# Scratch-tile pools split between GLA/attention and merge/MLP temporaries, with the first GLA head's gates and projections issued earlier in the LRU loop

A Trainium2 kernel in Tile, reviewed for correctness before it was run.

## The reference

~~~python
import jax, jax.numpy as jnp
from jax import lax
import numpy as np
D_MODEL = 1024
BATCH = 1
SEQ = 256
DEPTH = 2
CTX_LEN = 256
GRID_W = 64
NORM_EPS = 1e-6
LRU_WIDTH = D_MODEL
LRU_BLOCKS = 16
LRU_BLOCK_W = LRU_WIDTH // LRU_BLOCKS
CONV_WIDTH = 4
RGLRU_C = 8.0
GLA_HEADS = 4
GLA_DK = D_MODEL // 2 // GLA_HEADS
GLA_DV = D_MODEL // GLA_HEADS
GLA_GATE_RANK = 16
GLA_TAU = 16.0
GLA_CHUNK = 64
ATT_HEADS = 8
ATT_KV_HEADS = 2
ATT_GROUP = ATT_HEADS // ATT_KV_HEADS
HEAD_DIM = 128
Q_BLOCK = 128
ROPE_THETA = 10000.0
ROPE_AXIS_DIM = HEAD_DIM // 2
D_FF = 4 * D_MODEL
N_BRANCHES = 3
BRANCH_WIDTH = D_MODEL
PROJ_WIDTHS = (LRU_WIDTH, LRU_WIDTH,
               GLA_HEADS * GLA_DK, GLA_HEADS * GLA_DK, GLA_HEADS * GLA_DV, GLA_HEADS * GLA_DV, 2 * GLA_GATE_RANK,
               ATT_HEADS * HEAD_DIM, ATT_KV_HEADS * HEAD_DIM, ATT_KV_HEADS * HEAD_DIM,
               N_BRANCHES * D_MODEL)
PROJ_SPLITS = tuple(sum(PROJ_WIDTHS[:i + 1]) for i in range(len(PROJ_WIDTHS) - 1))
D_PROJ = sum(PROJ_WIDTHS)
kernel_name = 'hybrid_rglru_gla_gqa_diffusion_trunk'
def rms_norm(x, g):
    xf = x.astype(jnp.float32)
    y = xf * lax.rsqrt(jnp.mean(xf * xf, axis=-1, keepdims=True) + NORM_EPS)
    return (y * g.astype(jnp.float32)).astype(x.dtype)
def modulate(x, g, shift, scale):
    return rms_norm(x, g) * (1 + scale) + shift
def centred_dwconv(x, w, b):
    y = lax.conv_general_dilated(x, w[:, None, :].astype(x.dtype), window_strides=(1,),
                                 padding=[((CONV_WIDTH - 1) // 2, CONV_WIDTH // 2)],
                                 dimension_numbers=('NWC', 'WIO', 'NWC'),
                                 feature_group_count=x.shape[-1])
    return y + b
def linear_scan(a, u, h0, reverse):
    def combine(e1, e2):
        a1, b1 = e1
        a2, b2 = e2
        return a1 * a2, a2 * b1 + b2
    a_cum, b_cum = lax.associative_scan(combine, (a, u), reverse=reverse, axis=1)
    return a_cum * h0[:, None, :] + b_cum
def rglru_coeffs(xc, a_w, a_b, x_w, x_b, lam):
    bn, n, w = xc.shape
    xh = xc.reshape(bn, n, LRU_BLOCKS, LRU_BLOCK_W)
    r = jax.nn.sigmoid(jnp.einsum('bnhi,hij->bnhj', xh, a_w).reshape(bn, n, w) + a_b).astype(jnp.float32)
    i = jax.nn.sigmoid(jnp.einsum('bnhi,hij->bnhj', xh, x_w).reshape(bn, n, w) + x_b)
    log_a = -RGLRU_C * r * jax.nn.softplus(-lam.astype(jnp.float32))
    a = jnp.exp(log_a)
    u = jnp.sqrt(-jnp.expm1(2.0 * log_a)) * (i * xc).astype(jnp.float32)
    return a, u
def rglru_branch(x_lat, y_lat, x_ctx, y_ctx, conv_w, conv_b, a_w, a_b, x_w, x_b, lam, ctx_out):
    xc_lat = centred_dwconv(x_lat, conv_w, conv_b)
    xc_ctx = centred_dwconv(x_ctx, conv_w, conv_b)
    bn, _, w = xc_ctx.shape
    h_lat = []
    h_ctx = []
    for d in range(2):
        rev = d == 1
        a_c, u_c = rglru_coeffs(xc_ctx, a_w[d], a_b[d], x_w[d], x_b[d], lam[d])
        hc = linear_scan(a_c, u_c, jnp.zeros((bn, w), jnp.float32), rev)
        h_end = hc[:, 0] if rev else hc[:, -1]
        a_l, u_l = rglru_coeffs(xc_lat, a_w[d], a_b[d], x_w[d], x_b[d], lam[d])
        h_lat.append(linear_scan(a_l, u_l, h_end, rev))
        h_ctx.append(hc)
    out_lat = ((h_lat[0] + h_lat[1]) * jax.nn.gelu(y_lat.astype(jnp.float32))).astype(x_lat.dtype)
    out_ctx = None
    if ctx_out:
        out_ctx = ((h_ctx[0] + h_ctx[1]) * jax.nn.gelu(y_ctx.astype(jnp.float32))).astype(x_ctx.dtype)
    return out_lat, out_ctx
def gla_chunked(q, k, v, g, s0, with_output):
    bn, n, h, dk = q.shape
    dv = v.shape[-1]
    nc = n // GLA_CHUNK
    def chunks(t):
        return t.reshape(bn, nc, GLA_CHUNK, h, t.shape[-1]).transpose(1, 0, 3, 2, 4)
    qc, kc, vc, gc = chunks(q), chunks(k), chunks(v), chunks(g)
    b = jnp.cumsum(gc, axis=3)
    b_last = b[:, :, :, -1:, :]
    u = jnp.einsum('nbhcd,nbhce->nbhde', kc * jnp.exp(b_last - b), vc)
    decay = jnp.exp(b_last[:, :, :, 0, :])
    def step(s, inp):
        dec, uu = inp
        return dec[..., None] * s + uu, s
    s_final, s_prev = lax.scan(step, s0, (decay, u))
    if not with_output:
        return None, s_final
    b_mid = b[:, :, :, GLA_CHUNK // 2 - 1:GLA_CHUNK // 2, :]
    scores = jnp.einsum('nbhid,nbhjd->nbhij', qc * jnp.exp(b - b_mid), kc * jnp.exp(b_mid - b))
    mask = jnp.tril(jnp.ones((GLA_CHUNK, GLA_CHUNK), dtype=bool))
    scores = jnp.where(mask, scores, 0.0)
    o = (jnp.einsum('nbhij,nbhje->nbhie', scores, vc)
         + jnp.einsum('nbhid,nbhde->nbhie', qc * jnp.exp(b), s_prev))
    return o.transpose(1, 0, 3, 2, 4).reshape(bn, n, h, dv), s_final
def gla_branch(q_lat, k_lat, v_lat, r_lat, z_lat, q_ctx, k_ctx, v_ctx, r_ctx, z_ctx,
               gate_w, gate_b, norm_g, ctx_out):
    def heads(q, k, v):
        bn, n, _ = q.shape
        qh = q.astype(jnp.float32).reshape(bn, n, GLA_HEADS, GLA_DK) * (GLA_DK ** -0.5)
        kh = k.astype(jnp.float32).reshape(bn, n, GLA_HEADS, GLA_DK)
        vh = v.astype(jnp.float32).reshape(bn, n, GLA_HEADS, GLA_DV)
        return qh, kh, vh
    def log_gate(z, d):
        bn, n, _ = z.shape
        zz = z[..., d * GLA_GATE_RANK:(d + 1) * GLA_GATE_RANK] @ gate_w[d] + gate_b[d]
        return (jax.nn.log_sigmoid(zz.astype(jnp.float32)) / GLA_TAU).reshape(bn, n, GLA_HEADS, GLA_DK)
    ql, kl, vl = heads(q_lat, k_lat, v_lat)
    qc, kc, vc = heads(q_ctx, k_ctx, v_ctx)
    bn = q_ctx.shape[0]
    s_zero = jnp.zeros((bn, GLA_HEADS, GLA_DK, GLA_DV), jnp.float32)
    o_lat = []
    o_ctx = []
    for d in range(2):
        gl, gcx = log_gate(z_lat, d), log_gate(z_ctx, d)
        lat_in = (ql, kl, vl, gl)
        ctx_in = (qc, kc, vc, gcx)
        if d == 1:
            lat_in = tuple(jnp.flip(t, axis=1) for t in lat_in)
            ctx_in = tuple(jnp.flip(t, axis=1) for t in ctx_in)
        oc, s_c = gla_chunked(*ctx_in, s_zero, ctx_out)
        ol, _ = gla_chunked(*lat_in, s_c, True)
        if d == 1:
            ol = jnp.flip(ol, axis=1)
            oc = jnp.flip(oc, axis=1) if ctx_out else None
        o_lat.append(ol)
        o_ctx.append(oc)
    def finish(o, r):
        bn_, n_ = o.shape[0], o.shape[1]
        on = rms_norm(o, norm_g).reshape(bn_, n_, GLA_HEADS * GLA_DV)
        return (on * jax.nn.silu(r.astype(jnp.float32))).astype(r.dtype)
    out_lat = finish(o_lat[0] + o_lat[1], r_lat)
    out_ctx = finish(o_ctx[0] + o_ctx[1], r_ctx) if ctx_out else None
    return out_lat, out_ctx
def rope_rotate(x, ang):
    half = x.shape[-1] // 2
    cos = jnp.cos(ang)[None, :, None, :]
    sin = jnp.sin(ang)[None, :, None, :]
    xf = x.astype(jnp.float32)
    x1, x2 = xf[..., :half], xf[..., half:]
    return jnp.concatenate([x1 * cos - x2 * sin, x2 * cos + x1 * sin], axis=-1).astype(x.dtype)
def axial_rope(x, ang_r, ang_c):
    return jnp.concatenate([rope_rotate(x[..., :ROPE_AXIS_DIM], ang_r),
                            rope_rotate(x[..., ROPE_AXIS_DIM:], ang_c)], axis=-1)
def gqa_attend(q, k, v):
    s = jnp.einsum('bqhgd,bkhd->bhgqk', q, k).astype(jnp.float32) * (HEAD_DIM ** -0.5)
    p = jax.nn.softmax(s, axis=-1)
    return jnp.einsum('bhgqk,bkhd->bqhgd', p.astype(v.dtype), v)
def gqa_branch(q_lat, k_lat, v_lat, q_ctx, k_ctx, v_ctx, q_norm_g, k_norm_g, ang_r, ang_c, ctx_out):
    bn, n, _ = q_lat.shape
    l = q_ctx.shape[1]
    def heads(t, h):
        return t.reshape(t.shape[0], t.shape[1], h, HEAD_DIM)
    ql = axial_rope(rms_norm(heads(q_lat, ATT_HEADS), q_norm_g), ang_r, ang_c)
    kl = axial_rope(rms_norm(heads(k_lat, ATT_KV_HEADS), k_norm_g), ang_r, ang_c)
    kc = rms_norm(heads(k_ctx, ATT_KV_HEADS), k_norm_g)
    vc = heads(v_ctx, ATT_KV_HEADS)
    k_all = jnp.concatenate([kc, kl], axis=1)
    v_all = jnp.concatenate([vc, heads(v_lat, ATT_KV_HEADS)], axis=1)
    nb = n // Q_BLOCK
    qb = ql.reshape(bn, nb, Q_BLOCK, ATT_KV_HEADS, ATT_GROUP, HEAD_DIM).transpose(1, 0, 2, 3, 4, 5)
    ob = lax.map(lambda blk: gqa_attend(blk, k_all, v_all), qb)
    out_lat = ob.transpose(1, 0, 2, 3, 4, 5).reshape(bn, n, ATT_HEADS * HEAD_DIM)
    out_ctx = None
    if ctx_out:
        qc = rms_norm(heads(q_ctx, ATT_HEADS), q_norm_g).reshape(bn, l, ATT_KV_HEADS, ATT_GROUP, HEAD_DIM)
        out_ctx = gqa_attend(qc, kc, vc).reshape(bn, l, ATT_HEADS * HEAD_DIM)
    return out_lat, out_ctx
def merge_branches(y_lru, y_gla, y_att, gate_logits, w_branch, w_out):
    g = jax.nn.sigmoid(gate_logits.astype(jnp.float32)).astype(y_lru.dtype)
    g1, g2, g3 = jnp.split(g, N_BRANCHES, axis=-1)
    m = g1 * (y_lru @ w_branch[0]) + g2 * (y_gla @ w_branch[1]) + g3 * (y_att @ w_branch[2])
    return m @ w_out
def squared_relu_mlp(h, w1, w2):
    return jnp.square(jax.nn.relu(h @ w1)) @ w2
def trunk_layer(x, x_ctx, c_silu, cc_silu, mod_w, mod_b, norm1_g, norm2_g, w_in,
                conv_w, conv_b, lru_a_w, lru_a_b, lru_x_w, lru_x_b, lru_lambda,
                gla_gate_w, gla_gate_b, gla_norm_g, q_norm_g, k_norm_g,
                w_branch, w_out, mlp_w1, mlp_w2, ang_r, ang_c, ctx_out):
    sh1, sc1, ga1, sh2, sc2, ga2 = jnp.split((c_silu @ mod_w + mod_b)[:, None, :], 6, axis=-1)
    sh1c, sc1c, ga1c, sh2c, sc2c, ga2c = jnp.split(cc_silu @ mod_w + mod_b, 6, axis=-1)
    h = modulate(x, norm1_g, sh1, sc1)
    hc = modulate(x_ctx, norm1_g, sh1c, sc1c)
    lx, ly, gq, gk, gv, gr, gz, aq, ak, av, bg = jnp.split(h @ w_in, PROJ_SPLITS, axis=-1)
    lxc, lyc, gqc, gkc, gvc, grc, gzc, aqc, akc, avc, bgc = jnp.split(hc @ w_in, PROJ_SPLITS, axis=-1)
    y1, y1c = rglru_branch(lx, ly, lxc, lyc, conv_w, conv_b, lru_a_w, lru_a_b, lru_x_w, lru_x_b,
                           lru_lambda, ctx_out)
    y2, y2c = gla_branch(gq, gk, gv, gr, gz, gqc, gkc, gvc, grc, gzc, gla_gate_w, gla_gate_b,
                         gla_norm_g, ctx_out)
    y3, y3c = gqa_branch(aq, ak, av, aqc, akc, avc, q_norm_g, k_norm_g, ang_r, ang_c, ctx_out)
    x = x + ga1 * merge_branches(y1, y2, y3, bg, w_branch, w_out)
    x = x + ga2 * squared_relu_mlp(modulate(x, norm2_g, sh2, sc2), mlp_w1, mlp_w2)
    if not ctx_out:
        return x, None
    x_ctx = x_ctx + ga1c * merge_branches(y1c, y2c, y3c, bgc, w_branch, w_out)
    x_ctx = x_ctx + ga2c * squared_relu_mlp(modulate(x_ctx, norm2_g, sh2c, sc2c), mlp_w1, mlp_w2)
    return x, x_ctx
def setup_inputs(seed: int = 0) -> dict:
    key = jax.random.key(seed)
    ks = jax.random.split(key, 32)
    f32 = jnp.float32
    nrm = lambda k, shape, s: jax.random.normal(k, shape, f32) * s
    a8 = jax.random.uniform(ks[14], (DEPTH, 2, LRU_WIDTH), f32, minval=0.9, maxval=0.999)
    s_lam = a8 ** (1.0 / RGLRU_C)
    lru_lambda = jnp.log(s_lam) - jnp.log1p(-s_lam)
    return {
        'x': nrm(ks[0], (BATCH, SEQ, D_MODEL), 1.0),
        'c': nrm(ks[1], (BATCH, D_MODEL), 1.0),
        'ctx': nrm(ks[2], (BATCH, CTX_LEN, D_MODEL), 1.0),
        'c_ctx': nrm(ks[3], (D_MODEL,), 1.0),
        'mod_w': nrm(ks[4], (DEPTH, D_MODEL, 6 * D_MODEL), 0.5 * D_MODEL ** -0.5),
        'mod_b': nrm(ks[5], (DEPTH, 6 * D_MODEL), 0.01),
        'norm1_g': 1.0 + nrm(ks[6], (DEPTH, D_MODEL), 0.02),
        'norm2_g': 1.0 + nrm(ks[7], (DEPTH, D_MODEL), 0.02),
        'w_in': nrm(ks[8], (DEPTH, D_MODEL, D_PROJ), D_MODEL ** -0.5),
        'conv_w': nrm(ks[9], (DEPTH, CONV_WIDTH, LRU_WIDTH), CONV_WIDTH ** -0.5),
        'conv_b': nrm(ks[10], (DEPTH, LRU_WIDTH), 0.01),
        'lru_a_w': nrm(ks[11], (DEPTH, 2, LRU_BLOCKS, LRU_BLOCK_W, LRU_BLOCK_W), LRU_BLOCK_W ** -0.5),
        'lru_a_b': nrm(ks[12], (DEPTH, 2, LRU_WIDTH), 0.01),
        'lru_x_w': nrm(ks[13], (DEPTH, 2, LRU_BLOCKS, LRU_BLOCK_W, LRU_BLOCK_W), LRU_BLOCK_W ** -0.5),
        'lru_x_b': nrm(ks[15], (DEPTH, 2, LRU_WIDTH), 0.01),
        'lru_lambda': lru_lambda,
        'gla_gate_w': nrm(ks[16], (DEPTH, 2, GLA_GATE_RANK, GLA_HEADS * GLA_DK), GLA_GATE_RANK ** -0.5),
        'gla_gate_b': nrm(ks[17], (DEPTH, 2, GLA_HEADS * GLA_DK), 0.1),
        'gla_norm_g': 1.0 + nrm(ks[18], (DEPTH, GLA_DV), 0.02),
        'q_norm_g': 1.0 + nrm(ks[19], (DEPTH, HEAD_DIM), 0.02),
        'k_norm_g': 1.0 + nrm(ks[20], (DEPTH, HEAD_DIM), 0.02),
        'w_branch': nrm(ks[21], (DEPTH, N_BRANCHES, BRANCH_WIDTH, D_MODEL), BRANCH_WIDTH ** -0.5),
        'w_out': nrm(ks[22], (DEPTH, D_MODEL, D_MODEL), D_MODEL ** -0.5),
        'mlp_w1': nrm(ks[23], (DEPTH, D_MODEL, D_FF), D_MODEL ** -0.5),
        'mlp_w2': nrm(ks[24], (DEPTH, D_FF, D_MODEL), D_FF ** -0.5),
    }
def reference(x, c, ctx, c_ctx, mod_w, mod_b, norm1_g, norm2_g, w_in, conv_w, conv_b,
              lru_a_w, lru_a_b, lru_x_w, lru_x_b, lru_lambda, gla_gate_w, gla_gate_b, gla_norm_g,
              q_norm_g, k_norm_g, w_branch, w_out, mlp_w1, mlp_w2):
    n_lat = x.shape[1]
    rows = n_lat // GRID_W
    row_pos = jnp.repeat(jnp.arange(rows), GRID_W).astype(jnp.float32)
    col_pos = jnp.tile(jnp.arange(GRID_W), rows).astype(jnp.float32)
    inv_freq = ROPE_THETA ** (-jnp.arange(0, ROPE_AXIS_DIM, 2, dtype=jnp.float32) / ROPE_AXIS_DIM)
    ang_r = row_pos[:, None] * inv_freq[None, :]
    ang_c = col_pos[:, None] * inv_freq[None, :]
    c_silu = jax.nn.silu(c)
    cc_silu = jax.nn.silu(c_ctx)
    x_ctx = ctx
    for l in range(DEPTH):
        x, x_ctx = trunk_layer(x, x_ctx, c_silu, cc_silu, mod_w[l], mod_b[l], norm1_g[l], norm2_g[l], w_in[l],
                               conv_w[l], conv_b[l], lru_a_w[l], lru_a_b[l], lru_x_w[l], lru_x_b[l],
                               lru_lambda[l], gla_gate_w[l], gla_gate_b[l], gla_norm_g[l],
                               q_norm_g[l], k_norm_g[l], w_branch[l], w_out[l], mlp_w1[l], mlp_w2[l],
                               ang_r, ang_c, l < DEPTH - 1)
    return x
_drawn_inputs = setup_inputs
def setup_inputs(seed=0):
    import zlib
    import numpy as np
    out = dict(_drawn_inputs(seed))
    spreads = {}
    factors = {'norm1_g': 4.576,
     'norm2_g': 4.681,
     'conv_b': 3.386,
     'lru_a_b': 40.656,
     'lru_x_b': 34.413,
     'gla_gate_b': 8.0,
     'gla_norm_g': 8.0,
     'q_norm_g': 8.0,
     'k_norm_g': 8.0}
    for name, (base, spread) in spreads.items():
        noise = np.random.default_rng([zlib.crc32(name.encode()), seed]).standard_normal(out[name].shape)
        drawn = base * np.exp(spread * noise) if base else spread * noise
        out[name] = __import__('jax').numpy.asarray(drawn.astype(out[name].dtype))
    for name, factor in factors.items():
        out[name] = (out[name] * factor).astype(out[name].dtype)
    return out
~~~

## The kernel before

This version passed the check below.

Parts that the change does not touch are left out, as marked.

~~~python
from contextlib import ExitStack
import concourse.bass as bass
import concourse.tile as tile
from concourse import mybir
from concourse._compat import with_exitstack
F32 = mybir.dt.float32
F32R = mybir.dt.float32r
U32 = mybir.dt.uint32
AF = mybir.ActivationFunctionType
ALU = mybir.AluOpType
PSUM = bass.MemoryType.PSUM
D = 1024
KT = 8
T = 512
EPS = 1e-6
NT2, NT1 = 13, 15
LYS0, LYS1 = (3, 2, 2, 1, 0), (3, 2, 2, 1, 0)
MG = (0, 0, 4, 8, 8), (0, 0, 4, 8, 8)
QORD = "q0mmfq1mmmfummm", "q0mmfq1mmmmmmf"
WSPB, EBB, WRB = 3, 1, 3
NSPL = 5
WQ = 1
E_KC, E_QC, E_O, E_NEW, E_DEC, E_K, E_V, E_KT, E_PT = "V", "S", "S", "S", "G", "S", "S", "V", "V"
E_LYH, E_LXH, E_LXL = "S", "S", "V"
PMM = 4
NHP = 800
GZP, G0P = 2, 6
AHEAD = 800
L_SM, L_PT = 4.0, 1.5
M_A, M_S = 300, 2.0
NDVE = (0, 2, 5)
NL = 2
O_LX, O_LY, O_GQ, O_GK, O_GV, O_GR, O_GZ = 0, 1024, 2048, 2560, 3072, 4096, 5120
O_AQ, O_AK, O_AV, O_BG = 5152, 6176, 6432, 6688
PCOLS = {}
_n = 0
for _name, _w in (("n1", 8), ("n2", 8), ("modb", 48), ("cw", 32), ("cb", 8), ("ab", 16), ("xb", 16),
                  ("lam", 16), ("gb", 8), ("gng", 2), ("qg", 1), ("kg", 1)):
    PCOLS[_name] = (_n, _n + _w)
    _n += _w
NPAR = _n
def weight_order(l):
    o = []
    o += [("in", O_LY + 128 * i) for i in range(8)]
    o += [("in", O_LX + 128 * i) for i in range(8)]
    def head(h):
        return ([("in", O_GK + 128 * h), ("in", O_GQ + 128 * h)]
                + [("tok", O_GV + 256 * h, j) for j in range(4) if h % 2 == 0]
                + [("in", O_GR + 256 * h), ("in", O_GR + 256 * h + 128)])
    def merge(b, i):
        return [("br", b, i), ("in", O_BG + 1024 * b + 128 * i)]
    for h in range(2):
        o += head(h)
    for i in range(4):
        o += merge(0, i)
    o += head(2)
    for i in range(4, 8):
        o += merge(0, i)
    o += head(3)
    for c in (O_AK, O_AQ, O_AQ + 512):
        o += [("tok", c, j) for j in range(4)]
    for b in (1, 2):
        for i in range(8):
            o += merge(b, i)
    o += [("out", i) for i in range(8)]
    for c in range(5):
        if c < 4:
            o += [("w1", 8 * c + i) for i in range(8)]
        if c > 0:
            o += [("w2", c - 1, i) for i in range(8)]
    return o
class Tokens:
    def __init__(self, t, first):
        self.t, self.first = t, first
    def __getitem__(self, key):
        p, k, s = key
        return self.t[p, k, s.start - self.first:(T if s.stop is None else s.stop) - self.first]
@with_exitstack
def trunk_kernel(ctx: ExitStack, tc: tile.TileContext, out: bass.AP, d: dict):
    nc = tc.nc
    V, S, G, P = nc.vector, nc.scalar, nc.gpsimd, nc.tensor
    const = ctx.enter_context(tc.tile_pool(name="const", bufs=1))
    wraw = ctx.enter_context(tc.tile_pool(name="wraw", bufs=WRB))
    wsp = ctx.enter_context(tc.tile_pool(name="wsp", bufs=WSPB))
    hp = ctx.enter_context(tc.tile_pool(name="hp", bufs=1))
    yp = ctx.enter_context(tc.tile_pool(name="yp", bufs=2))
    bigp = ctx.enter_context(tc.tile_pool(name="bigp", bufs=1))
    lp = ctx.enter_context(tc.tile_pool(name="lp", bufs=1))
    t2 = ctx.enter_context(tc.tile_pool(name="t2", bufs=NT2))
    t1 = ctx.enter_context(tc.tile_pool(name="t1", bufs=NT1))
    sm = ctx.enter_context(tc.tile_pool(name="sm", bufs=2))
    ps_mm = ctx.enter_context(tc.tile_pool(name="ps_mm", bufs=PMM, space=PSUM))
    ps_mx = ctx.enter_context(tc.tile_pool(name="ps_mx", bufs=8 - PMM, space=PSUM))
    def tmp():
        return t2.tile([128, 512], F32, name="t2")
    def tmp1(dt=F32, shape=(128, 256)):
        return t1.tile(list(shape), dt, name="t1")
    def rsqrt(dst, src, scale, eps):
        n = src.shape[-1]
        V.tensor_scalar(dst, src, scale, eps, op0=ALU.mult, op1=ALU.add)
        G.tensor_tensor(dst, dst, mhalf[:, :n], op=ALU.pow)
    def cp(e):
        return {"V": V.tensor_copy, "S": S.copy, "G": G.tensor_copy}[e]
    def mx():
        return ps_mx.tile([128, 512], F32, name="mx")
    ident = const.tile([128, 128], F32, name="ident")
    masks = const.tile([128, 2, 128], F32, name="masks")
    rmask = const.tile([128, 512], F32, name="rmask")
    par = const.tile([128, NL, NPAR], F32, name="par")
    cs = const.tile([128, KT, 32], F32, name="cs")
    ones = const.tile([128, 128], F32, name="ones")
    meanc = const.tile([128, 1], F32, name="meanc")
    epsc = const.tile([128, 1], F32, name="epsc")
    G.memset(cs, 0.0)
    c8 = const.tile([128, KT, 2], F32, name="c8")
    nc.sync.dma_start(c8, d["cs"])
    nc.sync.dma_start(ident, d["ident"])
    mhalf = const.tile([128, 16], F32, name="mhalf")
    G.memset(mhalf, -0.5)
    G.memset(ones, 1.0)
    G.memset(meanc, 1.0)
    G.memset(epsc, 1e-30)
    pick = const.tile([128, 2, 32], F32, name="pick")
    G.memset(pick, 0.0)
    for b in range(2):
        G.memset(pick[:, b, b:b + 1], 1.0)
    def pc(l, name, a=0, n=None):
        lo, hi = PCOLS[name]
        return par[:, l, lo + a:hi if n is None else lo + a + n]
    th = const.tile([128, KT, 2], F32, name="th")
    S.activation(th, c8, AF.Tanh, scale=0.5)
    V.scalar_tensor_tensor(th, th, 1.0, c8, op0=ALU.add, op1=ALU.mult)
    V.tensor_scalar(cs[:, :, 0:2], th, 0.5, None, op0=ALU.mult)
    def load_x():
        x = bigp.tile([128, KT, T], F32, name="big")
        for k in range(0, KT, 2):
            nc.sync.dma_start(x[:, k:k + 2, :], d["xt"][:, k:k + 2, :])
        return x
    x1 = load_x()
    nc.sync.dma_start(par, d["par"])
    order = {(l,) + w: i for i, (l, w) in enumerate((l, w) for l in range(NL) for w in weight_order(l))}
    def weight(*key, hi=None, lo=None, ahead=AHEAD):
        with tc.high_priority(ahead):
            r = wraw.tile([128, 1024], F32, name="wraw")
            nc.sync.dma_start(r, d["wt"][order[key]])
            wh = wsp.tile([128, 1024], F32R, name="wh")
            wl = wsp.tile([128, 1024], F32R, name="wl")
            if hi == "V":
                V.tensor_copy(wh, r)
            else:
                S.copy(wh, r)
            (G if lo == "G" else V).tensor_tensor(wl, r, wh.bitcast(F32), op=ALU.subtract)
        return wh, wl
    clock = [0.0]
    tasks = []
# ... lines 156 to 188 left out
    def gemm(w, xh, xl, c0, c1=T):
        wh, wl = (a.rearrange("p (k m) -> p k m", k=8) for a in w)
        n = c1 - c0
        ps = ps_mm.tile([128, 512], F32, name="mm")
        for k in range(KT):
# ... lines 194 to 197 left out
            mm(ps[:, :n], wl[:, k, :], a, start=False, stop=k == KT - 1)
        return ps[:, :n]
    def gemm_tok(l, c, hh, hl, ts):
        ps = {t: ps_mm.tile([128, 512], F32, name="mm") for t in ts}
        for j in range(4):
            wh, wl = (a.rearrange("p (k m) -> p k m", k=2) for a in weight(l, "tok", c, j))
            for t in ts:
                s = slice(128 * t, 128 * t + 128)
                for i in range(2):
# ... lines 207 to 210 left out
                    mm(ps[t], hl[:, k, s], wh[:, i, :], start=False, stop=k == KT - 1)
        return ps
    def split_to(hi, lo, src):
        S.copy(hi, src)
        V.tensor_tensor(lo, src, hi.bitcast(F32), op=ALU.subtract)
    modT = [lp.tile([128, 48, 2], F32, name=f"modT{l}") for l in range(NL)]
# ... lines 217 to 235 left out
    def mods(l, us, pace, nd=KT):
        halves = [(u, j) for u in us for j in range(2)]
        def load(u, j, k):
            with tc.high_priority(M_A):
                t = tmp()
                nc.sync.dma_start(t, d["mod_w"][l, u][:, k, 512 * j:512 * j + 512])
            return t
        def turn():
            if last:
# ... lines 245 to 249 left out
        for u, j in halves:
            bs = (0, 1) if l == 0 or u < 2 else (1,)
            acc = [tmp() for _ in bs]
            terms = [(pick[:, b, :], a) for a, b in zip(acc, bs)]
            nx = load(u, j, 0)
# ... lines 255 to 274 left out
    def mod_load(l, u, h, tag):
        t = yp.tile([128, KT, 2, 256], F32, name="modw", tag=tag)
# ... lines 277 to 279 left out
        else:
            nc.sync.dma_start(t.rearrange("p k h c -> p k (h c)"), src[:, :, 512 * h:512 * h + 512])
        return t
    def mod_half(l, u, h, t):
        dsts = (4 * u + 2 * h, 8 + 4 * u + 2 * h) if u < 2 else (8 * u + 4 * h, 8 * u + 4 * h + 2)
# ... lines 285 to 287 left out
    def norm_stats(x, c0, c1=T):
        n = c1 - c0
        nt = n // 128
        acc = tmp()
        S.activation(acc[:, :n], x[:, 0, c0:c1], AF.Square)
        for k in range(1, KT):
            sq = tmp()
            S.activation(sq[:, :n], x[:, k, c0:c1], AF.Square)
            V.tensor_tensor(acc[:, :n], acc[:, :n], sq[:, :n], op=ALU.add)
# ... lines 297 to 299 left out
        rs = sm.tile([128, 4], F32, name="rs")
        rsqrt(rs[:, :nt], ps[:, :nt], 1.0 / D, EPS)
        pb = mx()
        for t in range(nt):
            dg = tmp1()
            V.tensor_scalar(dg[:, :128], ident, rs[:, t:t + 1], None, op0=ALU.mult)
            P.matmul(pb[:, 128 * t:128 * t + 128], ones, dg[:, :128], start=True, stop=True)
        sb = tmp()
        S.copy(sb[:, :n], pb[:, :n])
        return pb, sb
    def norm_mul(l, which):
        a = sm.tile([128, 8, 2], F32, name="amul")
        g = pc(l, "n1" if which == 1 else "n2").unsqueeze(2).to_broadcast([128, 8, 2])
        return (hp.tile([128, KT, T], F32R, name="hh"), hp.tile([128, KT, T], F32R, name="hl"), a, g)
    def norm_apply(l, which, x, c0, c1, st, hn, ks):
# ... lines 315 to 320 left out
        for k in ks:
            h = tmp()
            if k % 2:
                G.tensor_tensor(h[:, :n], x[:, k, c0:c1], st[1][:, :n], op=ALU.mult)
# ... lines 325 to 342 left out
    c2 = const.tile([128, NL, 2, 16], F32, name="c2")
    lam = const.tile([128, NL, 16], F32, name="lam")
    la = const.tile([128, NL, 16], F32, name="la")
    lb = const.tile([128, NL, 16], F32, name="lb")
    lc = const.tile([128, NL, 16], F32, name="lc")
# ... lines 348 to 364 left out
    habx = const.tile([128, NL, 32], F32, name="habx")
# ... lines 366 to 368 left out
    for l in range(NL):
# ... lines 370 to 377 left out
        def ytiles(tag):
            if last:
                y = yp.tile([128, KT, T], F32R, name="yp", tag=tag)
                return Tokens(y, 0), Tokens(y, 256)
            return (Tokens(yp.tile([128, KT, T], F32R, name="yh"), 0), Tokens(yp.tile([128, KT, T], F32R, name="yl"), 0))
        y1h, y1l = ytiles("yh")
        ge = {}
        ws_ = [yp.tile([128, 4, 2, T], F32, name="lru", tag=t) for t in ("yh", "yl")]
        ws_.append((yp if last else bigp).tile([128, 4, 2, T], F32, name="lru", tag="yl" if last else "big"))
        def gate_y(i):
            w = first[i] if l == 0 and i < 2 else weight(l, "in", O_LY + 128 * i, hi=E_LYH)
            ps = gemm(w, hh, hl, c0)
            ge[i] = x[:, i, :256] if last else tmp()
            S.activation(ge[i], ps, AF.Gelu_apprx_tanh)
        xcs = {}
        def lru_conv(i):
            ps = gemm(weight(l, "in", O_LX + 128 * i, hi=E_LXH, lo=E_LXL, ahead=AHEAD if l or i > 1 else 0), hh, hl, 0)
            xc = xcs[i] = tmp()
            S.activation(xc, ps, AF.Identity, scale=pc(l, "cw", 8 + i, 1), bias=pc(l, "cb", i, 1))
            x3, p3 = (a.rearrange("p (s t) -> p s t", s=2) for a in (xc, ps))
# ... lines 398 to 400 left out
        def lru_gates(i):
            xc = xcs.pop(i)
            gw = sm.tile([128, 4, 128], F32, name="gw")
# ... lines 404 to 435 left out
        def gla_z():
            wz = tmp1(F32, (128, KT, 32))
            nc.sync.dma_start(wz, d["wz"][l])
            wzs = t2.tile([128, KT, 64], F32R, name="wzs", tag="t2")
            split_to(wzs[:, :, :32], wzs[:, :, 32:], wz)
            pz = mx()
            for k in range(KT):
# ... lines 443 to 447 left out
                if k:
                    hi()
            zt = tmp()
            zs = t2.tile([128, 512], F32R, name="zs", tag="t2")
            S.copy(zt[:32, :], pz[32:64, :])
# ... lines 453 to 455 left out
            V.tensor_tensor(zs[32:64, :], zt[:32, :], zs[:32, :].bitcast(F32), op=ALU.subtract)
            return zs
        def c64(t):
            return t.rearrange("p (c t) -> p c t", c=8)
        def gla_gates(h):
            gts = []
            eb = sm.tile([128, 2, 512], F32, name="eb", bufs=EBB)
            gwr = tmp1(F32, (128, 2, 128))
            nc.sync.dma_start(gwr[:96], d["glaw"][l, :, :, 128 * h:128 * h + 128])
            gws = tmp1(F32R, (128, 2, 128))
            S.copy(gws[:96], gwr[:96])
            V.tensor_tensor(gws[64:96], gwr[64:96], gws[64:96].bitcast(F32), op=ALU.subtract)
            for dd in range(2):
                pg = mx()
                P.matmul(pg, gws[:96, dd, :], zs[:96, :], start=True, stop=True)
                bz = pc(l, "gb", 4 * dd + h, 1)
                e, g = eb[:, dd, :], tmp()
                S.activation(e, pg, AF.Abs, bias=bz)
                V.tensor_scalar(g, pg, bz, 0.0, op0=ALU.add, op1=ALU.min)
                gts.append((e, g))
            S.activation(eb, eb, AF.Exp, scale=-1.0)
            S.activation(eb, eb, AF.Ln, bias=1.0)
            bs = []
            for dd, (e, g) in enumerate(gts):
                V.tensor_tensor(g, g, e, op=ALU.subtract)
                if dd == 0:
                    V.tensor_tensor_scan(e, rmask, g, 0.0, op0=ALU.mult, op1=ALU.add)
                else:
                    V.tensor_tensor_scan(e[:, ::-1], rmask, g[:, ::-1], 0.0, op0=ALU.mult, op1=ALU.add)
                bs.append(e)
            return bs
        v2 = {}
        def gla_proj(h):
            pk = gemm(weight(l, "in", O_GK + 128 * h), hh, hl, 0)
            k_ = tmp()
            cp(E_K)(k_, pk)
            pq = gemm(weight(l, "in", O_GQ + 128 * h), hh, hl, c0)
            q_ = tmp()
            S.activation(q_[:, c0:], pq, AF.Copy, scale=128.0 ** -0.5)
            if h % 2 == 0:
                for t, ps in gemm_tok(l, O_GV + 256 * h, hh, hl, range(4)).items():
                    for a in range(2):
                        v2[h + a, t] = tmp1()
                        cp(E_V)(v2[h + a, t], ps[:, 256 * a:256 * a + 256])
            v_ = [v2.pop((h, t)) for t in range(4)]
            return k_, q_, v_
        LYS = LYS0, LYS1
        ly = iter(range(8))
        for j in range(LYS[l][0]):
            gate_y(next(ly))
        lru_conv(0)
        for i in range(0, 8, 2):
            lru_conv(i + 1)
            lru_gates(i)
            if i < 6:
                lru_conv(i + 2)
            lru_gates(i + 1)
            for j in range(2):
                lru_decay(i + j)
            tt = ws_[1][:, i % 4:i % 4 + 2]
            S.activation(tt, tt, AF.Sqrt, scale=0.25, bias=epsc)
            for j in range(LYS[l][i // 2 + 1]):
                gate_y(next(ly))
            for j in range(2):
                lru_scan(i + j)
            if i == GZP:
                zs = gla_z()
            if i == G0P:
                first_head = gla_gates(0), gla_proj(0)
        hg = sm.tile([128, 2], F32, name="hg")
        V.tensor_scalar(hg, pc(l, "gng"), 0.5, None, op0=ALU.mult)
        y2h, y2l = ytiles("yl")
        def gla(h):
            bs, (k_, q_, v_) = (gla_gates(h), gla_proj(h)) if h else first_head
            lo = c0 // 64
            nq = 8 - lo
            t0 = c0 // 128
            st = [[None] * 4 for _ in range(2)]
            pts, qhs, kts = [], [], []
            for dd in range(2):
                b = c64(bs[dd])
                il, im = (63, 31) if dd == 0 else (0, 32)
                f0, f1 = (0, 1) if dd == 0 else (1, 0)
                bl = b[:, :, il:il + 1]
                bm = b[:, lo:, im:im + 1]
                e2, e1 = tmp(), tmp()
                V.tensor_tensor(c64(e2), bl.to_broadcast([128, 8, 64]), b, op=ALU.subtract)
                S.activation(e2, e2, AF.Exp, scale=1.0 / 16)
                S.activation(e1, bs[dd], AF.Exp, scale=1.0 / 16)
                e1p = e1.rearrange("p (t f c) -> p t f c", t=4, f=2)
                dec = sm.tile([128, 4, 2], F32, name="dec")
                cp(E_DEC)(dec, e1p[:, :, :, il])
                e2p = e2.rearrange("p (t f c) -> p t f c", t=4, f=2)
                kp = k_.rearrange("p (t f c) -> p t f c", t=4, f=2)
                qp = q_.rearrange("p (t f c) -> p t f c", t=4, f=2)
                kh = e2
                khp = kh.rearrange("p (t f c) -> p t f c", t=4, f=2)
                V.tensor_tensor(khp, kp, e2p, op=ALU.mult)
                kc = tmp1(F32, (128, 4, 64))
                cp(E_KC)(kc, khp[:, :, f0, :])
                V.tensor_tensor(khp[:, :, f0, :], kc, dec[:, :, f1].unsqueeze(2).to_broadcast([128, 4, 64]),
                                op=ALU.mult)
                decp = sm.tile([128, 4], F32, name="decp")
                V.tensor_tensor(decp, dec[:, :, 0], dec[:, :, 1], op=ALU.mult)
                qh = e1
                qhp = qh.rearrange("p (t f c) -> p t f c", t=4, f=2)
                V.tensor_tensor(qhp[:, t0:], qp[:, t0:], e1p[:, t0:], op=ALU.mult)
                qc = tmp1(F32, (128, 4, 64))
                cp(E_QC)(qc[:, t0:], qhp[:, t0:, f1, :])
                V.tensor_tensor(qhp[:, t0:, f1, :], qc[:, t0:],
                                dec[:, t0:, f0].unsqueeze(2).to_broadcast([128, 4 - t0, 64]), op=ALU.mult)
                qhs.append(qh)
                em, en = tmp(), tmp()
                V.tensor_tensor(c64(em)[:, lo:], b[:, lo:], bm.to_broadcast([128, nq, 64]), op=ALU.subtract)
                S.activation(en[:, c0:], em[:, c0:], AF.Exp, scale=-1.0 / 16)
                S.activation(em[:, c0:], em[:, c0:], AF.Exp, scale=1.0 / 16)
                V.tensor_tensor(em[:, c0:], em[:, c0:], q_[:, c0:], op=ALU.mult)
                V.tensor_tensor(en[:, c0:], en[:, c0:], k_[:, c0:], op=ALU.mult)
                psc = mx()
                for t in range(t0, 4):
                    c = slice(128 * t, 128 * t + 128)
                    P.matmul(psc[:, c], en[:, c], em[:, c], start=True, stop=True)
                for t in range(t0, 4):
                    P.matmul(psc[64 * f0:64 * f0 + 64, 128 * t + 64 * f1:128 * t + 64 * f1 + 64],
                             kc[:, t, :], qc[:, t, :], start=True, stop=True)
                pt = tmp().rearrange("p (t c) -> p t c", t=4)
                G.memset(pt[:, t0:], 0.0)
                V.copy_predicated(pt[:, t0:, :], masks[:, dd:dd + 1, :].to_broadcast([128, 4 - t0, 128]).bitcast(U32),
# ... lines 584 to 587 left out
                for t in seq[:3]:
                    P.transpose(pkt[:, 128 * t:128 * t + 128], kh[:, 128 * t:128 * t + 128], ident)
                kt = tmp()
                if dd == 0:
                    cp(E_KT)(kt[:, :384], pkt[:, :384])
                else:
                    S.copy(kt[:, :256], pkt[:, :256])
                    S.copy(kt[:, 384:], pkt[:, 384:])
                kts.append((kt, decp))
            for dd, (kt, decp) in enumerate(kts):
                seq = (0, 1, 2, 3) if dd == 0 else (1, 0, 3, 2)
                cur = None
                for j, t in enumerate(seq):
                    st[dd][t] = cur
                    if j == 3:
                        break
                    pu = mx()
                    P.matmul(pu[:, :256], kt[:, 128 * t:128 * t + 128], v_[t], start=True, stop=True)
                    new = tmp1()
                    if cur is None:
                        cp(E_NEW)(new, pu[:, :256])
                    else:
                        V.scalar_tensor_tensor(new, cur, decp[:, t:t + 1], pu[:, :256], op0=ALU.mult, op1=ALU.add)
                    cur = new
            pt = tmp().rearrange("p (t c) -> p t c", t=4)
            V.tensor_tensor(pt[:, t0:], pts[0][:, t0:], pts[1][:, t0:], op=ALU.add)
            ss = sm.tile([128, 4], F32, name="gss")
            rs = sm.tile([128, 4], F32, name="grs")
            on = [tmp1() for _ in range(4 - t0)]
            for t in range(t0, 4):
                c = slice(128 * t, 128 * t + 128)
                po = mx()
                mm = [(pt[:, t, :], v_[t])]
                mm += [(qhs[dd][:, c], st[dd][t]) for dd in range(2) if st[dd][t] is not None]
                for j, (a, b) in enumerate(mm):
                    P.matmul(po[:, :256], a, b, start=j == 0, stop=j == len(mm) - 1)
                o = on[t - t0]
                S.activation(o, po[:, :256], AF.Square, accum_out=ss[:, t:t + 1])
                cp(E_O)(o, po[:, :256])
            rsqrt(rs[:, t0:], ss[:, t0:], 1.0 / 256, EPS)
            for t in range(t0, 4):
                o = on[t - t0]
                V.tensor_scalar(o, o, rs[:, t:t + 1], None, op0=ALU.mult)
            ys = []
            for j in range(2):
                pr = gemm(weight(l, "in", O_GR + 256 * h + 128 * j), hh, hl, c0)
                y = tmp()
                S.activation(y[:, c0:], pr, AF.Tanh, scale=0.5)
                V.scalar_tensor_tensor(y[:, c0:], y[:, c0:], 1.0, pr, op0=ALU.add, op1=ALU.mult)
                ys.append(y)
            for j, y in enumerate(ys):
                po = mx()
                for t in range(t0, 4):
                    P.transpose(po[:, 128 * t:128 * t + 128], on[t - t0][:, 128 * j:128 * j + 128], ident)
                V.scalar_tensor_tensor(y[:, c0:], po[:, c0:], hg[:, j:j + 1], y[:, c0:],
                                       op0=ALU.mult, op1=ALU.mult)
                split_to(y2h[:, 2 * h + j, c0:], y2l[:, 2 * h + j, c0:], y[:, c0:])
        m = None
        def merge(b, i, yh, yl):
            pb = gemm(weight(l, "br", b, i), yh, yl, c0)
            pg = gemm(weight(l, "in", O_BG + 1024 * b + 128 * i), hh, hl, c0)
            g = tmp()
            S.activation(g[:, c0:], pg, AF.Tanh, scale=0.5)
            if b == 0:
                V.scalar_tensor_tensor(m[:, i, :], g[:, c0:], 1.0, pb, op0=ALU.add, op1=ALU.mult)
            else:
                V.scalar_tensor_tensor(g[:, c0:], g[:, c0:], 1.0, pb, op0=ALU.add, op1=ALU.mult)
                V.tensor_tensor(m[:, i, :], m[:, i, :], g[:, c0:], op=ALU.add)
            if b == 2:
                split_to(mh[:, i, c0:], ml[:, i, c0:], m[:, i, :])
        m = x[:, :, :256] if last else bigp.tile([128, KT, T], F32, name="big")
        for h in range(4):
            gla(h)
            for i in range(MG[l][h], MG[l][h + 1]):
                merge(0, i, y1h, y1l)
        rt_ = tmp().rearrange("p (a b) -> p a b", a=4)
        nc.sync.dma_start(rt_, d["ropeg"][l])
        cst = tmp().rearrange("p (a b c) -> p a b c", a=2, b=2)
        nc.sync.dma_start(cst, d["ropec"])
        tab = [tmp().rearrange("p (a b c) -> p a b c", a=2, b=2) for _ in range(2)]
        for a in range(2):
            for b in range(2):
                V.tensor_tensor(tab[a][:, b], cst[:, b],
                                rt_[:, 2 * a + b:2 * a + b + 1, :].to_broadcast([128, 2, 128]), op=ALU.mult)
        def rope(dst, src, a, t):
            tw = tmp1()
            s3 = src.rearrange("p (h x) -> p h x", h=2)
            d3 = dst.rearrange("p (h x) -> p h x", h=2)
            s5 = src.rearrange("p (q f x) -> p q f x", q=4, f=2)
            t5 = tw.rearrange("p (q f x) -> p q f x", q=4, f=2)
            sn = tab[a][:, 1, t].rearrange("p (q f x) -> p q f x", q=2, f=2)
            for h in range(2):
                V.tensor_tensor(t5[:, 2 * h:2 * h + 2], s5[:, 2 * h:2 * h + 2, ::-1, :], sn, op=ALU.mult)
            V.tensor_tensor(d3, s3, tab[a][:, 0, t].unsqueeze(1).to_broadcast([128, 2, 128]), op=ALU.mult)
            V.tensor_tensor(dst, dst, tw, op=ALU.add)
        ssk = sm.tile([128, 8], F32, name="ssk")
        ks = [tmp1() for _ in range(4)]
        av = []
        for t, ps in gemm_tok(l, O_AK, hh, hl, range(4)).items():
            for j in range(2):
                S.activation(ks[t][:, 128 * j:128 * j + 128], ps[:, 128 * j:128 * j + 128], AF.Square,
                             accum_out=ssk[:, 2 * t + j:2 * t + j + 1])
            S.copy(ks[t], ps[:, :256])
            a = tmp1()
            V.tensor_copy(a, ps[:, 256:])
            av.append(a)
        rsk = sm.tile([128, 8], F32, name="rsk")
        rsqrt(rsk, ssk, 1.0 / 128, EPS)
        for t in range(4):
            for j in range(2):
                V.tensor_scalar(ks[t][:, 128 * j:128 * j + 128], ks[t][:, 128 * j:128 * j + 128],
                                rsk[:, 2 * t + j:2 * t + j + 1], None, op0=ALU.mult)
            if t >= 2:
                kr = tmp1()
                rope(kr, ks[t], 1, t - 2)
                ks[t] = kr
        kT = []
        for j in range(2):
            pt = mx()
            for t in range(4):
                P.transpose(pt[:, 128 * t:128 * t + 128], ks[t][:, 128 * j:128 * j + 128], ident)
            k_ = tmp()
            S.activation(k_[:, :256], pt[:, :256], AF.Copy, scale=pc(l, "kg"))
            S.copy(k_[:, 256:], pt[:, 256:])
# ... lines 712 to 714 left out
        def gqa_q(j):
            qT = []
            ssq = sm.tile([128, 4, 4 - t0], F32, name="ssq")
# ... lines 718 to 730 left out
            for g in range(2):
                for a in range(2):
                    pt = mx()
                    for t in range(t0, 4):
                        P.transpose(pt[:, 128 * t:128 * t + 128], qss[g, t][:, 128 * a:128 * a + 128], ident)
                    q = tmp()
                    if not last:
                        S.activation(q[:, :256], pt[:, :256], AF.Copy, scale=pc(l, "qg"))
                    S.copy(q[:, 256:], pt[:, 256:])
                    qT.append(q)
            rs = sm.tile([128, 4, 4 - t0], F32, name="rsq")
            rsqrt(rs.rearrange("p a b -> p (a b)"), ssq.rearrange("p a b -> p (a b)"), 1.0, 128.0 * EPS)
            return qT, rs
        def attend(j, gs, qT, rs):
            for g in gs:
                po = mx()
                for t in range(t0, 4):
# ... lines 748 to 751 left out
                    mxs = sm.tile([128, 4], F32, name="mxs", bufs=4)
                    V.tensor_reduce(mxs[:, 0:1], psc[:, :128 * nk], axis=mybir.AxisListType.X, op=ALU.max)
                    V.tensor_scalar(mxs[:, 1:2], mxs[:, 0:1], r, -1.0, op0=ALU.mult, op1=ALU.mult)
                    p = tmp()
                    S.activation(p[:, :128 * nk], psc[:, :128 * nk], AF.Exp, scale=r, bias=mxs[:, 1:2],
                                 accum_out=mxs[:, 2:3])
# ... lines 758 to 761 left out
                    for i in range(nk):
                        tp(pt[:, 128 * i:128 * i + 128], p[:, 128 * i:128 * i + 128])
                    pT = tmp()
                    cp(E_PT)(pT[:, :128 * nk], pt[:, :128 * nk])
                    yield L_PT
                    for i in range(nk):
                        mm(po[:, 128 * t:128 * t + 128], av[i][:, 128 * j:128 * j + 128],
                           pT[:, 128 * i:128 * i + 128], start=i == 0, stop=i == nk - 1)
                split_to(y3h[:, 4 * j + g, c0:], y3l[:, 4 * j + g, c0:], po[:, c0:])
        mi = iter(range(8))
        qs = {}
        for st_ in QORD[l]:
            if st_ == "q":
                qs[len(qs)] = gqa_q(len(qs))
            elif st_ in "01":
                for g in ((0, 1), (2, 3)):
                    spawn(attend(int(st_), g, *qs[int(st_)]))
            elif st_ == "f":
                finish()
            elif st_ == "m":
                merge(1, next(mi), y2h, y2l)
            elif st_ == "u" and l == 0:
                spawn(mods(0, range(2, 6), 2.8, KT - 2))
        if l:
            finish()
        mh, ml = ytiles("yh")
        for i in range(8):
            merge(2, i, y3h, y3l)
        need(l, 2)
        ga = sm.tile([128, 8, 2], F32, name="ga1")
        V.tensor_scalar(ga, modT[l][:, 16:24, :], 0.5, None, op0=ALU.mult)
        if l == 0:
            x = load_x()
        def residual(i, ps, s0, a, b):
            for s in range(a // 256, b // 256):
                c = slice(256 * s, 256 * s + 256)
                V.scalar_tensor_tensor(x[:, i, c], ps[:, 256 * s - a:256 * s - a + 256], s0[:, i, s:s + 1], x[:, i, c],
                                       op0=ALU.mult, op1=ALU.add)
        hn = None
        halves = ((256, 512),) if last else ((0, 256), (256, 512))
        if last:
            mq = [mod_load(l, 5, h, ("yh", "yl")[h]) for h in range(2)]
        for a, b in halves:
            for i in range(8):
                residual(i, gemm(weight(l, "out", i), mh, ml, a, b), ga, a, b)
            if hn is None:
                hn = norm_mul(l, 2)
            if last:
                mod_half(l, 5, 0, mq[0])
            with tc.high_priority(NHP):
                st = norm_stats(x, a, b)
            if last:
                mod_half(l, 5, 1, mq[1])
                done.add((l, 5))
            need(l, 3, 4)
            with tc.high_priority(NHP):
                norm_apply(l, 2, x, a, b, st, hn, range(8))
        hh, hl = hn[:2]
        hid = {}
        def up(c, i, a, b):
            uh, ul = hid[c]
            ps = gemm(weight(l, "w1", 8 * c + i), hh, hl, a, b)
            r, r2 = tmp()[:, :b - a], tmp()[:, :b - a]
            S.activation(r, ps, AF.Relu)
            V.scalar_tensor_tensor(r2, ps, 0.0, r, op0=ALU.max, op1=ALU.mult)
            split_to(uh[:, i, a:b], ul[:, i, a:b], r2)
        def down(c, i, a, b):
            residual(i, gemm(weight(l, "w2", c, i), *hid[c], a, b), modT[l][:, 40:48, :], a, b)
        for c in range(5):
            if c < 4:
                hid[c] = ytiles(("yh", "yl")[c % 2])
                n = NSPL if c == 0 and not last else 0
                for a, b in halves:
                    for i in range(n):
                        up(c, i, a, b)
                for i in range(n, 8):
                    up(c, i, c0, T)
            if c == 0:
                need(l, 5)
            if c == 4 and not last:
                need(1, 0, 1)
                hn1 = norm_mul(l + 1, 1)
                for a, b in halves[::-1]:
                    for i in range(8):
                        down(3, i, a, b)
                    with tc.high_priority(NHP):
                        norm_apply(l + 1, 1, x, a, b, norm_stats(x, a, b), hn1, range(8))
            elif c > 0:
                for i in range(8):
                    down(c - 1, i, c0, T)
                    if c == 4:
                        nc.sync.dma_start(out[:, i, :], x[:, i, 256:])
            if l == 0 and c == 0:
                spawn(mods(1, range(5), 4.5))
        x1 = x
_DIN = ("wt", "mod_w", "xt", "cs", "par", "lruw", "glaw", "wz", "ropeg", "ropec", "ident", "masks", "rmask")
def layout(inp):
    import numpy as np
    f = np.float32
    A = {k: np.asarray(v) for k, v in inp.items()}
    a = {}
    def ktile(w, c, n):
        return w[:, c:c + n].reshape(8, 128, n).transpose(1, 0, 2)
    tiles = []
    for l in range(NL):
        for w in weight_order(l):
            if w[0] == "in":
                tiles.append(ktile(A["w_in"][l], w[1], 128))
            elif w[0] == "tok":
                tiles.append(ktile(A["w_in"][l], w[1], 512)[:, 2 * w[2]:2 * w[2] + 2])
            elif w[0] == "br":
                tiles.append(ktile(A["w_branch"][l, w[1]], 128 * w[2], 128))
            elif w[0] == "out":
                tiles.append(ktile(A["w_out"][l], 128 * w[1], 128))
            elif w[0] == "w1":
                tiles.append(ktile(A["mlp_w1"][l], 128 * w[1], 128))
            else:
                tiles.append(ktile(A["mlp_w2"][l][1024 * w[1]:1024 * w[1] + 1024], 128 * w[2], 128))
# ... lines 880 to 882 left out
    a["mod_w"] = np.ascontiguousarray(mw.reshape(NL, 8, 128, 6, 1024).transpose(0, 3, 2, 1, 4))
    xt = np.concatenate([A["ctx"][0], A["x"][0]], axis=0).T
    a["xt"] = np.ascontiguousarray(xt.reshape(8, 128, T).transpose(1, 0, 2))
    a["cs"] = np.stack([A["c_ctx"].reshape(8, 128).T, A["c"][0].reshape(8, 128).T], axis=2)
# ... lines 887 to 931 left out
    a["rmask"] = np.ascontiguousarray(np.broadcast_to((np.arange(T) % 64 != 0).astype(f), (128, T)))
    return {k: np.ascontiguousarray(v) for k, v in a.items()}
def kernel(**inputs):
    import numpy as np
# ... lines 936 to 939 left out
    d = {n: nc.dram_tensor(n, arrays[n].shape, F32, kind="ExternalInput").ap() for n in _DIN}
    out = nc.dram_tensor("out", (128, 8, 256), F32, kind="ExternalOutput").ap()
# ... lines 942 to 944 left out
    o = np.asarray(r.results[0]["out"])
    return np.ascontiguousarray(o.transpose(2, 1, 0).reshape(1, 256, 1024))
~~~

## The change

The merge gates and the MLP's squared-ReLU temporaries get their own three-slot pool, so that they no longer queue behind the long-lived GLA and attention scratch tiles. The main scratch pool shrinks by the same three slots, so the SBUF footprint stays the same. The first GLA head's gate and projection work also moves ahead of the last two LRU scans, giving TensorE and ScalarE work while VectorE scans.

~~~diff
--- before.py
+++ after.py
@@ -12,13 +12,13 @@
 D = 1024
 KT = 8
 T = 512
 EPS = 1e-6
-NT2, NT1 = 13, 15
+NT2, NT1 = 10, 15
 LYS0, LYS1 = (3, 2, 2, 1, 0), (3, 2, 2, 1, 0)
 MG = (0, 0, 4, 8, 8), (0, 0, 4, 8, 8)
 QORD = "q0mmfq1mmmfummm", "q0mmfq1mmmmmmf"
-WSPB, EBB, WRB = 3, 1, 3
+WSPB, EBB, G2B, WRB = 3, 1, 3, 3
 NSPL = 5
 WQ = 1
 E_KC, E_QC, E_O, E_NEW, E_DEC, E_K, E_V, E_KT, E_PT = "V", "S", "S", "S", "G", "S", "S", "V", "V"
 E_LYH, E_LXH, E_LXL = "S", "S", "V"
@@ -87,13 +87,16 @@
     bigp = ctx.enter_context(tc.tile_pool(name="bigp", bufs=1))
     lp = ctx.enter_context(tc.tile_pool(name="lp", bufs=1))
     t2 = ctx.enter_context(tc.tile_pool(name="t2", bufs=NT2))
     t1 = ctx.enter_context(tc.tile_pool(name="t1", bufs=NT1))
+    g2 = ctx.enter_context(tc.tile_pool(name="g2", bufs=G2B))
     sm = ctx.enter_context(tc.tile_pool(name="sm", bufs=2))
     ps_mm = ctx.enter_context(tc.tile_pool(name="ps_mm", bufs=PMM, space=PSUM))
     ps_mx = ctx.enter_context(tc.tile_pool(name="ps_mx", bufs=8 - PMM, space=PSUM))
     def tmp():
         return t2.tile([128, 512], F32, name="t2")
+    def gtmp():
+        return g2.tile([128, 512], F32, name="g2")
     def tmp1(dt=F32, shape=(128, 256)):
         return t1.tile(list(shape), dt, name="t1")
     def rsqrt(dst, src, scale, eps):
         n = src.shape[-1]
@@ -515,14 +518,14 @@
             tt = ws_[1][:, i % 4:i % 4 + 2]
             S.activation(tt, tt, AF.Sqrt, scale=0.25, bias=epsc)
             for j in range(LYS[l][i // 2 + 1]):
                 gate_y(next(ly))
+            if i == G0P:
+                first_head = gla_gates(0), gla_proj(0)
             for j in range(2):
                 lru_scan(i + j)
             if i == GZP:
                 zs = gla_z()
-            if i == G0P:
-                first_head = gla_gates(0), gla_proj(0)
         hg = sm.tile([128, 2], F32, name="hg")
         V.tensor_scalar(hg, pc(l, "gng"), 0.5, None, op0=ALU.mult)
         y2h, y2l = ytiles("yl")
         def gla(h):
@@ -645,9 +648,9 @@
         m = None
         def merge(b, i, yh, yl):
             pb = gemm(weight(l, "br", b, i), yh, yl, c0)
             pg = gemm(weight(l, "in", O_BG + 1024 * b + 128 * i), hh, hl, c0)
-            g = tmp()
+            g = gtmp()
             S.activation(g[:, c0:], pg, AF.Tanh, scale=0.5)
             if b == 0:
                 V.scalar_tensor_tensor(m[:, i, :], g[:, c0:], 1.0, pb, op0=ALU.add, op1=ALU.mult)
             else:
@@ -820,9 +823,9 @@
         hid = {}
         def up(c, i, a, b):
             uh, ul = hid[c]
             ps = gemm(weight(l, "w1", 8 * c + i), hh, hl, a, b)
-            r, r2 = tmp()[:, :b - a], tmp()[:, :b - a]
+            r, r2 = gtmp()[:, :b - a], gtmp()[:, :b - a]
             S.activation(r, ps, AF.Relu)
             V.scalar_tensor_tensor(r2, ps, 0.0, r, op0=ALU.max, op1=ALU.mult)
             split_to(uh[:, i, a:b], ul[:, i, a:b], r2)
         def down(c, i, a, b):
~~~

## The check

The check is the build for the chip, then a run in the instruction-level simulator with its race detector on. The run must end, and the outputs must be finite and agree with the reference within bounds. The ways it can end:

A. it passes
B. a data race: two accesses to the same memory (SBUF, PSUM or DRAM) that nothing orders, a PSUM bank conflict among them
C. a semaphore race: a wait that different increments can meet, or an increment or clear that is not ordered with a wait and can change what the wait sees
D. deadlock or hang: instructions wait on each other for ever, whether the build finds the cycle, the simulator stops, or the run times out
E. NaN or inf turns up in an output or on the way
F. wrong values: finite, but they differ from the reference by more than the check allows
G. a read of memory that was never written or still holds another tile's data, or an access out of bounds
H. the build refuses the kernel: no space, an operand or instruction that the hardware rules do not allow, or a check of the builder such as low-precision accumulation
I. the chip stops the program with an error

## The review, before the run

**SBUF space.** Thirteen 2 KiB `t2` slots become ten, and `g2` adds three of the same `[128, 512]` F32 shape. The total per partition is unchanged, so an allocation failure is unlikely.

**Slots of `g2`.** `merge` holds one `g`, finished within the call. `up` holds `r` and `r2`, both dead after `split_to`. The peak is two of three slots. All reads stay inside the written range: `g[:, c0:]`, or the `[:, :b - a]` slices.

**Slots of `t2` in `gla`.** This is a main risk. In code order, at the `dd == 1` line `em, en = tmp(), tmp()`, these tiles are live:
- `zs`, which `gla_gates` still needs for later heads (h < 3);
- `k_` and `q_`;
- from `dd == 0`: `qh` (its `e1`), `pt` and `kt`;
- from `dd == 1`: `e2`, `e1`, `em` and `en`.

That is ten of ten. `pt` is first written by `G.memset`, after the score matmuls that last read `em` and `en`, so it needs no eleventh slot. The earlier `kh` dies at its transposes. Head 3 needs nine.

**Slots of `t2` in attention.** `tab` holds 2, `kT` 2, one `qT` set 4, and the two `attend` tasks one `p` or `pT` each. That is ten again. The merge `g` that used to be the eleventh is now in `g2`. `QORD` places `f` before the second `q`, so two `qT` sets never coexist.

**Slots of `t2` in the LRU, layer 0.** `LYS0` leaves at most five `ge` tiles live, plus one or two `xc`. At the moved call, `zs`, `ge[6]`, `ge[7]`, two `g`, `k_` and `q_` make at most seven. During the last scans five remain.

**Why an exact fit can still build.** First writes of one tag follow code order. Whenever code-order liveness is at most ten, the oldest pending instruction can always obtain its slot.

**Least trusted place: the tail of `mods(1, range(5), 4.5)`.** It is spawned after chunk 0 of layer 0's MLP, and `need(1, 0, 1)` forces only two of its five units. It can therefore run on into layer 1. Between steps it holds an `acc` and a prefetched `nx`, two or three `t2` tiles. If it is alive inside layer 1's `gla(0)`, demand becomes 12 or 13, which fitted before but not now, and the build would find a deadlock.

An estimate, assuming the clock counts microseconds and one yield per k:
- The task needs 10 halves × 8 × 4.5 = 360.
- A full gemm is 24 matmuls at about 0.213, or 5.1. After the spawn the MLP supplies about 56 full gemms, or 287.
- Layer 1's LRU gemms add about 61, and `gla_proj(0)` about 28. The total is about 377 before `gla(0)`'s body.

The task therefore probably drains just in time, but the omitted yields could push it over.

**The moved call.** `zs` is made at `i == GZP` (2), before `G0P` (6). `gla_gates(0)` and `gla_proj(0)` read `zs`, `hh`, `hl` and weights, none of which the scans produce. The weight table is indexed by key, so issue order does not alter which weight is read. `eb` has one slot, and its previous user is the preceding layer's last head. Eight `v2` tiles in `t1` now overlap the scans, leaving seven of fifteen.

**PSUM.** `gemm_tok` takes all four `ps_mm` banks, as before. The earlier users are evacuated before it in code order.

**Races and semaphores.** All touched memory is pool tiles, so the framework orders it. No manual semaphore appears in the changed code.

**Numerics and initialisation.** The arithmetic and operand ranges are the same, so neither wrong values nor NaN is expected.

Chances: A 0.55, B 0.01, C 0.01, D 0.38, E 0.01, F 0.01, G 0.01, H 0.02, I 0.00.

Forecast: A.

## The result

The version deadlocked.

~~~text
DeadlockException: Deadlock detected!
Tile t2_11053 (needed by I-11055, InstActivation from kernel.py::573) is waiting for a slot of tag 't2' (without tag= or offset=, a tile's tag is its name) of pool 't2' (bufs=10); all of that tag's slots are held by t2_10774, t2_10810, t2_10935, t2_10998, t2_11026, t2_11033, t2_11035, t2_11036, t2_11052, zs_10443.
Tile mm_11426 (needed by I-11427, InstMatmult from kernel.py::162) is waiting for a slot of tag 'mm' (without tag= or offset=, a tile's tag is its name) of pool 'ps_mm' (bufs=4); all of that tag's slots are held by mm_11126, mm_11163, mm_11231, mm_11267.
Tile wh_11539 (needed by I-11541, InstTensorCopy from kernel.py::154) is waiting for a slot of tag 'wh' (without tag= or offset=, a tile's tag is its name) of pool 'wsp' (bufs=3); all of that tag's slots are held by wh_11422, wh_11456, wh_11505.
Tile wraw_11639 (needed by I-11640, InstDMACopy from kernel.py::148) is waiting for a slot of tag 'wraw' (without tag= or offset=, a tile's tag is its name) of pool 'wraw' (bufs=3); all of that tag's slots are held by wraw_11537, wraw_11571, wraw_11605.
If the tiles on a line above must be live at the same time, raise bufs= for their tag or give some of them another tag.
  line 945, in kernel: with tile.TileContext(nc) as tc:
~~~

## The repair

A later version passed the same check. Against the failing version:

~~~diff
--- before.py
+++ after.py
@@ -584,19 +584,19 @@
                 pt = tmp().rearrange("p (t c) -> p t c", t=4)
                 G.memset(pt[:, t0:], 0.0)
                 V.copy_predicated(pt[:, t0:, :], masks[:, dd:dd + 1, :].to_broadcast([128, 4 - t0, 128]).bitcast(U32),
                                   psc.rearrange("p (t c) -> p t c", t=4)[:, t0:, :])
                 pts.append(pt)
                 seq = (0, 1, 2, 3) if dd == 0 else (1, 0, 3, 2)
                 pkt = mx()
                 for t in seq[:3]:
                     P.transpose(pkt[:, 128 * t:128 * t + 128], kh[:, 128 * t:128 * t + 128], ident)
-                kt = tmp()
+                kt = gtmp()
                 if dd == 0:
                     cp(E_KT)(kt[:, :384], pkt[:, :384])
                 else:
                     S.copy(kt[:, :256], pkt[:, :256])
                     S.copy(kt[:, 384:], pkt[:, 384:])
                 kts.append((kt, decp))
             for dd, (kt, decp) in enumerate(kts):
                 seq = (0, 1, 2, 3) if dd == 0 else (1, 0, 3, 2)
                 cur = None
@@ -628,19 +628,19 @@
                 S.activation(o, po[:, :256], AF.Square, accum_out=ss[:, t:t + 1])
                 cp(E_O)(o, po[:, :256])
             rsqrt(rs[:, t0:], ss[:, t0:], 1.0 / 256, EPS)
             for t in range(t0, 4):
                 o = on[t - t0]
                 V.tensor_scalar(o, o, rs[:, t:t + 1], None, op0=ALU.mult)
             ys = []
             for j in range(2):
                 pr = gemm(weight(l, "in", O_GR + 256 * h + 128 * j), hh, hl, c0)
-                y = tmp()
+                y = gtmp()
                 S.activation(y[:, c0:], pr, AF.Tanh, scale=0.5)
                 V.scalar_tensor_tensor(y[:, c0:], y[:, c0:], 1.0, pr, op0=ALU.add, op1=ALU.mult)
                 ys.append(y)
             for j, y in enumerate(ys):
                 po = mx()
                 for t in range(t0, 4):
                     P.transpose(po[:, 128 * t:128 * t + 128], on[t - t0][:, 128 * j:128 * j + 128], ident)
                 V.scalar_tensor_tensor(y[:, c0:], po[:, c0:], hg[:, j:j + 1], y[:, c0:],
                                        op0=ALU.mult, op1=ALU.mult)
~~~

## Which parts matter

Each of these was run through the same check:

- only the part of the repair at lines 593 to 593 (from `kt = tmp()`) of the failing version: passed the check
- only the part of the repair at lines 637 to 637 (from `y = tmp()`) of the failing version: deadlocked, as before

## Why

**What the change did to the budget.** `NT2, NT1 = 10, 15` takes three slots from `t2`. The new `g2` pool takes over only the merge gate and the MLP temporaries. Neither is live inside `gla`, so `gla` lost three slots and got nothing back.

**The waiter.** Line 593 is `kt = tmp()`; counting back, line 573 is `S.activation(en[:, c0:], em[:, c0:], AF.Exp, scale=-1.0 / 16)`. The waiting tile is therefore `en`. If tiles and instructions share one counter, the printed code fits the numbers:

- `pt` 11026, then memset, predicated copy, `pkt` and three transposes (11027–11032), `kt` 11033, one copy 11034;
- `e2`, `e1` 11035 and 11036, fifteen numbers, `em` 11052, `en` 11053, the subtraction 11054, the Exp I-11055.

The single copy after `kt` 11033 marks the `dd == 0` trip, so the waiter is in the `dd == 1` trip. Between `e1` 10998 and `pt` 11026 there is room for exactly four score matmuls, so `t0 == 2`, which is layer 1. No merge and no `gemm_tok` fits between this head and the next, so it is head 0.

**The holders, in code order before `en`:**

- `zs_10443`, read again by `gla_gates` of later heads;
- `k_` 10774 and `q_` 10810;
- t2_10935, discussed below;
- from `dd == 0`: `qh` 10998, `pt` 11026, `kt` 11033;
- from `dd == 1`: `e2` 11035, `e1` 11036, `em` 11052.

That is ten, and `en` is the eleventh. Nine of them have readers at or after line 573 in code order that wait for `en` or for work behind it, so they cannot be released first.

**The extra tile.** Number 10935 falls inside `gemm_tok`, which makes no `t2` tile of its own. The tile most likely comes from an interleaved task; the code that steps the tasks is left out. In the printed code the only task that can still be running by then is `mods(1, range(5), 4.5)`. Several gemms, including the one between mm_11126 and mm_11163, contain three numbers more than the printed code. That matches one task step: tile, DMA, accumulate. For head 0 the body of `gla` up to line 573 calls no `gemm` or `gemm_tok` and uses `P.matmul` directly, so the task cannot step there. Its tile's next reader comes after `en` in code order.

**The other three lines follow from this.** mm_11126 and mm_11163 (the `O_GR` gemms) wait for `y` tiles from `t2`. mm_11231 and mm_11267 (the next head's `k` and `q` gemms) wait for their copies. With the four `mm` banks held, mm_11426 waits, and `wh` and `wraw` fill up behind it.

**The repair.** `kt = gtmp()` removes 11033 from the list, so `en` gets the tenth slot. In `g2` the two `kt` tiles use two of three slots. That part alone passed. It removes this cycle rather than silencing the check, because `g2` is idle there.

`y = gtmp()` comes after `en` in code order, and no `y` is among the holders. Alone it deadlocked as before, so moving `y` does not lift this failure.

**Not settled.** Whether 10935 is an `acc` or a prefetched `nx` cannot be told, since parts of `mods` are left out. The repaired count is again ten of ten with one task tile; a second would exceed it. Whether moving `first_head` played any part was not run. Eleven `t2` slots and two `g2` slots: not run.

## On a chip

The deadlock is raised while the kernel is being built (the trace ends at `with tile.TileContext(nc) as tc:`), so no program reaches a chip. The shortage is real all the same: in the order in which the code writes them, at least eleven tiles are live at once in ten slots. Nothing shown says what a chip would do if the wait were left out.

## The review in hindsight

The review named the cause and chose another letter. It counted the ten tiles of `gla` correctly, called the tail of `mods(1, range(5), 4.5)` the least trusted place, and said a live task there would make the build find a deadlock.

The step that went wrong is "The task therefore probably drains just in time". It rested on an assumed clock unit and one yield per `k`, with a margin of 17 in 377, about 5 percent. Parts of the scheduling code and of `mods` are left out, so the estimate could not be made exact.

The visible code pointed the other way. Nothing printed forces the task to end before layer 1's `gla(0)`: `need(1, 0, 1)` covers two of five units, and `need(l, 2)` stands after the last `merge` calls. With ten of ten slots used, one task tile still held was fatal. The suspicion had been closed by an estimate, with no line of code behind it.

The tool shows ten held and one waiting, and moving `kt` alone was enough.

## What to carry to other kernels

When a scratch pool is shrunk because some users moved to another pool, recount the peak at every place the pool is used, first where those users were not live, since such places lose slots and gain nothing. Include tiles held by interleaved background tasks, and take a task as finished only where a line of code forces it to be. In a slot deadlock, order the waiting tiles by code position: here the earliest, `en` in `t2`, explains the others, and of the two parts of the repair run alone, the one that moved a tile from among its holders helped.
